# A change to a kernel

A Trainium2 kernel in raw Bass. Each change is traced through the code before it is run; then its result is given, and at the end why.

## The inputs

From the reference program:

~~~python
D_MODEL = 1024
BATCH = 1
SEQ = 256
DEPTH = 2
MEM_LEN = 256
GRID_W = 64
CHUNK = 128
Q_BLOCK = 128
EPS = 1e-6
GM_GROUPS = 4
GM_GROUP_DIM = 128
GM_WIDTH = GM_GROUPS * GM_GROUP_DIM
HEAD_DIM = 64
N_Q_HEADS = 8
N_KV_HEADS = 2
Q_PER_KV = N_Q_HEADS // N_KV_HEADS
ATT_WIDTH = N_Q_HEADS * HEAD_DIM
KV_WIDTH = N_KV_HEADS * HEAD_DIM
ROPE_THETA = 10000.0
MIX_WIDTH = GM_WIDTH + ATT_WIDTH
IN_WIDTH = 2 * GM_WIDTH + ATT_WIDTH + 2 * KV_WIDTH
SPLITS = (GM_WIDTH, 2 * GM_WIDTH, 2 * GM_WIDTH + ATT_WIDTH, 2 * GM_WIDTH + ATT_WIDTH + KV_WIDTH)
X_HEADS = 4
X_HEAD_DIM = D_MODEL // X_HEADS
N_EXPERTS = 16
EC_FACTOR = 2
EXPERT_FF = 1024
RWKV_HEADS = 8
RWKV_HEAD_DIM = 64
RWKV_DIM = RWKV_HEADS * RWKV_HEAD_DIM
DECAY_LORA = 64
ICLR_LORA = 64
GATE_LORA = 128
LNX_EPS = 64e-5
MLA_HEADS = 8
QK_NOPE_DIM = 64
QK_ROPE_DIM = 32
V_HEAD_DIM = 64
Q_LORA_RANK = 256
KV_LORA_RANK = 128
NEG_INF = -1e30
FFN_DIM = 2816
CONV_WIDTH = 3
NORM_EPS = 1e-6
MAX_POS_OFFSET = 1024
def setup_inputs(seed=0):
    out = dict(first_inputs(seed))
    for name, value in second_inputs(seed + 1).items():
        if name != "x":
            out[name + "_2"] = value
    return out
def setup_inputs(seed=0):
    import zlib
    import numpy as np
    out = dict(_drawn_inputs(seed))
    spreads = {}
    factors = {'xattn_norm_g': 4.088,
     'attn_norm_2': 2.767,
     'iclr_base_2': 2.971,
     'lnx_w_2': 6.483,
     'lnx_b_2': 6.608,
     'q_norm_2': 8.0,
     'kv_norm_2': 7.12,
     'conv_b_2': 3.676,
     'final_norm_2': 7.883,
     'ffn_norm_2': 2.969}
    for name, (base, spread) in spreads.items():
        noise = np.random.default_rng([zlib.crc32(name.encode()), seed]).standard_normal(out[name].shape)
        drawn = base * np.exp(spread * noise) if base else spread * noise
        out[name] = jnp.asarray(drawn.astype(out[name].dtype))
    for name, factor in factors.items():
        out[name] = (out[name] * factor).astype(out[name].dtype)
    return out
~~~

## The kernel

This version passes the check below. Parts that the changes do not touch are left out, as marked.

~~~python
import math
import numpy as np
import concourse.bass as bass
from concourse import mybir
from concourse.alu_op_type import AluOpType as ALU
F32 = mybir.dt.float32
F32R = mybir.dt.float32r
I32 = mybir.dt.int32
ACT = mybir.ActivationFunctionType
AX = mybir.AxisListType
P = 128
D = 1024
KD = D // P
T = 256
NT = T // P
L = 2
EPS = 1e-6
BANK = 512
GM_W, GM_G = 512, 4
NQ, NKV, HD = 8, 2, 64
HEADS_QK = NQ + NKV
XH, XD = 4, 256
E, CAP, FF = 16, 32, 1024
RW = 512
PAIRS = RW // P
UNITS = 2 * PAIRS * NT
CH = 32
# ... lines 28 to 35 left out
NF = FFN // P
NUP = NF // 2
LNX_EPS = 64e-5
SLOTS = 6
SLAB = 4096
class Slab:
    def __init__(self, slot, landed, held):
        self.slot, self.landed, self.held = slot, landed, held
# ... lines 44 to 61 left out
PLAN2, LANDED2, HELD2 = ring_plan(
    [(s, 1) for s in (0, 1, 2, 3)] + [(4, 3)] + [(s, 1) for s in (0, 1, 2, 3, 0, 1, 2, 3)] +
    [((4 + i) % SLOTS, 2) for i in range(NUP)] + [((4 + NUP + i) % SLOTS, 1) for i in range(NDN)])
H_OUT2, HALVES2 = 8, 12
W_IN2, W_LAT, W_GATES, W_ORW, W_OMLA, W_OUT2, W_UP, W_DN = 0, 4, 5, 9, 10, 11, 13, 13 + NUP
CONST_COLS = {}
def _const_layout():
    at = 0
# ... lines 70 to 81 left out
        at, width = CONST_COLS[name]
# ... lines 83 to 117 left out
    cols, at = {}, 0
# ... lines 119 to 132 left out
def columns(v):
# ... lines 134 to 165 left out
def group(name, pre=(), first=(), mid=(), second=(), post=()):
    GROUPS[name] = (pre, first, mid, second, post)
# ... lines 168 to 178 left out
    group(n, pre=[(n, c)])
# ... lines 180 to 192 left out
      first=[("h1_rstd", 1), ("k_rstd", 1), ("q_rstd", 1), ("v_rstd", 1), ("br_rstd", 1), ("h2_rstd", 1), ("h3_rstd", 1)],
# ... lines 194 to 196 left out
      first=[("h1_mean", 1), ("k_mean", 1), ("q_mean", 1), ("v_mean", 1), ("br_mean", 1), ("h2_mean", 1), ("h3_mean", 2)],
# ... lines 198 to 200 left out
      second=[("l_norm", 4)])
# ... lines 202 to 209 left out
      second=[("n1_T", 4), ("l_T", 2), ("n2_T", 4)])
group("norm_cols_a", first=[("h1_cols_a", KD), ("br_cols_a", KD), ("h2_cols_a", KD), ("h3_cols_a", 4)],
      second=[("n1_cols_a", KD), ("l_cols", 3), ("n2_cols_a", KD)])
group("norm_cols_d", first=[("h1_cols_d", KD), ("br_cols_d", KD), ("h2_cols_d", KD), ("h3_cols_d", 4)],
      second=[("n1_cols_d", KD), ("n1_whole", 1), ("n2_cols_d", KD)])
# ... lines 215 to 246 left out
    group(n, first=[(n, E)])
# ... lines 248 to 251 left out
    group(n, second=[(n, c)])
group("rw_act", second=[("rw_scaled", 14), ("lora_in", 1), ("lora_sig", 8), ("decays", 3)])
group("rw_dve", second=[("mu_set", 1), ("rw_cols", 14), ("log_w", 1), ("log_c", 4), ("c_less", 1)])
for n, c in (("pair_in", 4), ("tok_T", 8), ("tok_a", 8), ("prod_full", 7), ("prod_masked", 9), ("inv_full", 11), ("inv_a", 5),
             ("inv_d", 6), ("u_full", 2), ("u_rows", 2), ("wu_full", 4), ("wu_a", 2), ("wu_d", 2), ("q_full", 2), ("q_set", 2),
             ("g_full", 1), ("g_set", 1), ("h_full", 1), ("h_set", 1), ("state_full", 2 * (NCH - 2)),
# ... lines 258 to 266 stand in the diff
group("mem_lo", first=[("mem_lo", 1), ("mem_whole", 1)])
group("parts_hi", first=[("w1_hi", HALVES1)], second=[("w2_hi", HALVES2), ("w_hi", 2 * NUP + NF // 2)])
group("parts_lo", first=[("w1_lo", HALVES1)], second=[("w2_lo", HALVES2), ("w_lo", 2 * NUP + NF // 2)])
group("mla_act", second=[("q2_rows", 4), ("kv2_rows", 8), ("qk2_cols_a", 4), ("merged_cols_a", 4)])
group("mla_dve", second=[("qk2_rot", 1), ("qk2_cols_d", 4), ("merged", 4), ("merged_cols_d", 4)])
# ... lines 272 to 290 left out
    def at(self, signal, l, k=None):
        sem, base, per, at, n = self.of[signal]
        k = n if k is None else k
        return sem, l * per + (base + at) + k
    def prev(self, signal, l):
        sem, base, per, at, n = self.of[signal]
# ... lines 297 to 301 left out
def allocate(nc, ctx):
# ... lines 303 to 306 left out
    m.ring = sb("ring", SLOTS, SLAB)
# ... lines 308 to 320 left out
    area_at = -(-nc.sbuf_base // 32) * 32
    m.area = sb("area", AREA)
    m.pos_i = sb("pos_i", NT, dt=I32)
    extra_at = -(-nc.sbuf_base // 32) * 32
    m.extra = sb("extra", SLAB)
    m.ps = ctx.enter_context(nc.psum_tensor("ps", [P, 8, BANK], F32))
# ... lines 327 to 329 left out
    m.at, m.prev = m.s.at, m.s.prev
    def const(name):
        at, width = CONST_COLS[name]
        return m.con[:, at:at + width]
    m.const = const
    m.ident = const("ident")
    def par(cols, name):
        at, width = cols[name]
        return m.par[:, at:at + width]
    m.par1 = lambda name: par(PAR1, name)
    m.par2 = lambda name: par(PAR2, name)
    used = [0]
    def view(*shape, at=None):
        n = int(np.prod(shape))
        if at is not None:
            used[0] = at
        a = m.area[:, used[0]:used[0] + n]
        used[0] += n
        assert used[0] <= AREA, used[0]
        if len(shape) == 1:
            return a
        names = "abcd"[:len(shape)]
        return a.rearrange(f"p ({' '.join(names)}) -> p {' '.join(names)}", **dict(zip(names[1:], shape[1:])))
# ... lines 353 to 378 left out
    m.R, m.K, m.V = view(PAIRS, T, at=0), view(PAIRS, T), view(PAIRS, T)
    m.wa, m.gg = view(T), view(T)
    m.lat = view(NT, LAT)
    after_lat = used[0]
    m.KK, m.A, m.LW, m.C, m.E1 = (view(PAIRS, T) for _ in range(5))
# ... lines 384 to 392 left out
    m.mat["D2"], m.mat["D2T"] = view(UNITS, CH, at=after_lat + 4 * PAIRS * T), view(UNITS, CH)
    m.rb, m.WU = view(UNITS, P, at=after_lat + PAIRS * T), flat.rearrange("p (u n) -> p u n", n=P)
    m.G, m.H = view(PAIRS, NCH, HD, at=after_lat + PAIRS * T), view(PAIRS, NCH, HD, at=14656)
    m.S = view(NCH - 2, PAIRS, HD, at=9536)
    m.QT = m.C
# ... lines 398 to 403 stand in the diff
    m.qmT = view(MH, T, at=after_lat + 5 * PAIRS * T)
# ... lines 405 to 411 stand in the diff
    m.rope_tmp = view(2, NT * PE_D // 2, at=16384)
    m.cb = view(2, 2, T, at=2 * NF * T)
    def over(name, base, at, *shape):
        return nc.alloc_sbuf_tensor_at(name, [P, *shape], F32R, offset=base + 4 * at)
    m.act_hi, m.act_lo = over("act_hi", area_at, 0, NF, T), over("act_lo", area_at, NF * T, NF, T)
    m.hi = over("slab_hi", area_at, 12288, 2, SLAB // 2)
    m.hT_hi1 = over("hT_hi1", area_at, 10240, KD, T)
    m.hT_hi = over("hT_hi", area_at, 16384, KD, T)
    m.n1_hi = over("n1_hi", area_at, after_lat + 5 * PAIRS * T, KD, T)
# ... lines 421 to 426 stand in the diff
    m.fin1 = view(D, at=after_lat + 3 * PAIRS * T)
    m.fin2 = m.hT[:, 0:4, :].rearrange("p k n -> p (k n)")
    return m
def slab(m, slot, k, n):
    return m.ring[:, slot, 0:k * n].rearrange("p (k n) -> p k n", n=n)
def high(m, hi, lo, whole):
    return m.nc.scalar.activation(hi, whole, ACT.Copy)
def low(m, hi, lo, whole):
    return m.nc.vector.tensor_tensor(lo, whole, hi, ALU.subtract)
def act_high_columns(m, act, dst, gain, full, base, done, banks=range(4)):
    for b in banks:
        act.wait_ge(full, base + b + 1)
        for k in (2 * b, 2 * b + 1):
            m.nc.scalar.activation(dst[:, k, :], m.ps[:, b, (k % 2) * T:(k % 2 + 1) * T], ACT.Copy,
                                   scale=gain[:, k:k + 1]).then_inc(done, 1)
def dve_low_columns(m, dve, lo, hi, gain, high_done, base, done, banks=range(4)):
    for b in banks:
        dve.wait_ge(high_done, base + 2 * b + 2)
        for k in (2 * b, 2 * b + 1):
            m.nc.vector.scalar_tensor_tensor(lo[:, k, :], m.ps[:, b, (k % 2) * T:(k % 2 + 1) * T], gain[:, k:k + 1],
                                             hi[:, k, :], ALU.mult, ALU.subtract).then_inc(done, 1)
def exact(m, out, lhs, rhs, start, stop, **options):
    for i, (a, b) in enumerate(((0, 0), (0, 1), (1, 0))):
        ins = m.nc.tensor.matmul(out, lhs[a], rhs[b], start=start and i == 0, stop=stop and i == 2, **options)
        if i == 0:
            first = ins
    return first, ins
def act_squares(m, act, src, junk, sums, scale, done):
    for s, j, c in zip(src, junk, sums):
        m.nc.scalar.activation(j, s, ACT.Square, scale=scale, accum_out=c).then_inc(done, 1)
def pe_columns(m, src, full, banks=range(4), cols=lambda k: slice(k * P, (k + 1) * P), freed=None):
# ... lines 458 to 468 left out
def act_columns(m, act, dst, gain, full, base, done):
    for b in (0, 1):
        act.wait_ge(full, base + b + 1)
        for k in (2 * b, 2 * b + 1):
            m.nc.scalar.activation(dst[:, k, :], m.ps[:, b, (k % 2) * T:(k % 2 + 1) * T], ACT.Copy,
                                   scale=gain[:, k:k + 1]).then_inc(done, 1)
# ... lines 475 to 484 left out
    ins = None
# ... lines 486 to 491 left out
    ins = None
    for i, k in enumerate(ks):
        ins = m.nc.tensor.matmul(out, w[:, k, c:c + P], rhs[:, k, :], start=i == 0, stop=i == len(ks) - 1)
# ... lines 495 to 517 left out
    at = CONST_COLS["eps"][0] + eps
# ... lines 519 to 525 left out
    first, second, sums, out = m.stat[:, 0:2], m.stat[:, 2:4], m.stat[:, 66:68], m.stat[:, 64:66]
# ... lines 527 to 587 left out
    def into_slots(first, names, e, held, parts=2, skipped=0):
# ... lines 589 to 627 left out
    for nh, loaded in ((0, m.s("last_down_half")), (1, m.landed[LAST_SLOT])):
# ... lines 629 to 634 left out
    first, i = ((W_IN1, q // 2) if q < H_OUT else (W_OUT1, q - H_OUT) if q < H_XQ else
                (W_XQ, (q - H_XQ) // 2) if q < H_XV else (W_XV, (q - H_XV) // 2) if q < H_XO else (W_XO, q - H_XO))
    if first == W_IN1:
        i = IN_SLAB[q]
    slot, size = PLAN1[first + i].slot, SLAB // 2
# ... lines 640 to 643 left out
    at = IN_HALF[q] * size if first == W_IN1 else buffer * size if first == W_XV else 0
# ... lines 645 to 653 left out
def tensor_first(m, pe, l):
    nc, ps, at = m.nc, m.ps, m.at
    mm = nc.tensor.matmul
    def weights(i, k=KD, n=BANK):
        landed1(m, pe, l, i)
        return slab(m, PLAN1[i].slot, k, n)
    def used(i):
        return m.free[PLAN1[i].slot]
    def parts(q, n):
        pe.wait_ge(*at("w1_lo", l, q + 1))
        hi, lo = half1(m, q)[1:3]
        return [a if len(a.shape) == 3 else a.rearrange("p (k n) -> p k n", n=n) for a in (hi, lo)]
    def into_residual(first, q0, cols, half_cols, full, next_columns, second_bank_read=None):
        for j in range(4):
            nh, kh = j // 2, j % 2
# ... lines 669 to 686 left out
    columns = (m.hT_hi1, m.hT_lo)
    release = []
    def free_released(ins):
        ins.then_inc(used(release.pop()), 1)
# ... lines 691 to 705 left out
        for half in halves:
# ... lines 707 to 711 left out
        for half in range(2):
            first_columns(m, pe, l, half)
    def qk_columns(b):
        for i in range(2):
            for t in range(NT):
                if b < 2:
                    h = 2 * (2 * b + i)
                    src = m.rot[:, t, h:h + 2, :].rearrange("p a b -> p (a b)")
                else:
                    src = m.kd[:, t, i].rearrange("p a b -> p (a b)")
# ... lines 722 to 836 left out
        for half in range(2):
# ... lines 838 to 887 left out
    nc, ps, at, s = m.nc, m.ps, m.at, m.s
    mm = nc.tensor.matmul
# ... lines 890 to 895 left out
    for half in range(2):
# ... lines 897 to 912 left out
        ins = mm(ps[:, 5, t * E:(t + 1) * E], m.router_rows[:, t * P:(t + 1) * P], m.const("expert_sum"), start=True, stop=True)
# ... lines 914 to 918 left out
        ins = nc.tensor.transpose(ps[0:E, 0, t * P:(t + 1) * P], m.aff[:, t, :], m.ident)
# ... lines 920 to 925 left out
        ins = nc.tensor.transpose(ps[:, 1, t * E:(t + 1) * E], m.slots[0:E, t * P:(t + 1) * P], m.ident[0:E, 0:E])
# ... lines 927 to 948 left out
    def expert(e, first=False, second=False, third=False, last=False):
# ... lines 950 to 1020 left out
        for nh in range(2):
# ... lines 1022 to 1045 left out
    expert(0, first=True)
    expert(1, second=True)
# ... lines 1048 to 1056 left out
def two(bank):
    return bank.rearrange("p (a b) -> p a b", b=T)
S_MAX, S_SUM, S_INV = 128, 144, 160
S_XMAX, S_XSUM, S_XINV = 176, 184, 192
S_RMAX, S_RSUM, S_RINV = 200, 202, 204
S_XSCALE = 224
S_BOTH = 226
def scalar_first(m, act, l):
    nc, ps, at, s = m.nc, m.ps, m.at, m.s
    go = nc.scalar.activation
    col = lambda c: m.stat[:, c:c + 1]
    def high_columns(dst, src, gain):
        return go(dst, src, ACT.Copy, scale=gain)
# ... lines 1070 to 1199 left out
    for half in range(2):
# ... lines 1201 to 1250 left out
    at, s = m.at, m.s
# ... lines 1252 to 1270 left out
        nh, t = i // 2, i % 2
# ... lines 1272 to 1281 left out
        for half in halves:
# ... lines 1283 to 1295 left out
    v, ps, at, s = m.nc.vector, m.ps, m.at, m.s
# ... lines 1297 to 1344 left out
        scale = m.stat[:, 64 + t:65 + t]
# ... lines 1346 to 1368 left out
        ins = v.tensor_copy(m.kd[:, t], m.rot[:, t, NQ:, :].unsqueeze(2).to_broadcast([P, NKV, 2, HD]))
# ... lines 1370 to 1426 left out
    for half in range(2):
# ... lines 1428 to 1435 left out
    v, ps, at, s = m.nc.vector, m.ps, m.at, m.s
# ... lines 1437 to 1480 left out
    v, ps, at, s = m.nc.vector, m.ps, m.at, m.s
# ... lines 1482 to 1517 left out
        ins = v.tensor_scalar(m.onehot[:, t, :], m.const("iota_slot")[:, 0:CAP], m.topc[:, t, bass.ds(e, 1)],
                              m.stat[:, 64 + t:65 + t], ALU.is_equal, ALU.mult)
    ins.then_inc(s("onehot"), 1)
    for t in range(NT):
        ins = v.tensor_scalar(m.gated[:, t, :], m.const("iota_slot"), m.topc[:, t, bass.ds(e, 1)], m.aff[:, t, bass.ds(e, 1)],
                              ALU.is_equal, ALU.mult)
    ins.then_inc(s("gated"), 1)
def vector_experts(m, dve, l):
    v, ps, at, s = m.nc.vector, m.ps, m.at, m.s
# ... lines 1527 to 1593 left out
    every, first, second = slice(0, KD), slice(0, KD // 2), slice(KD // 2, KD)
# ... lines 1595 to 1630 left out
def landed2(m, eng, l, i):
    g = PLAN2[i]
    eng.wait_ge(m.landed[g.slot], l * LANDED2[g.slot] + (L * LANDED1_LAYER[g.slot] + g.landed))
# ... lines 1634 to 1637 left out
def tensor_second(m, pe, l):
    nc, ps, at, s = m.nc, m.ps, m.at, m.s
    mm = nc.tensor.matmul
    release = []
    def landed(i):
        landed2(m, pe, l, i)
    def weights(i, k=KD, n=BANK):
        landed(i)
        return slab(m, PLAN2[i].slot, k, n)
    def used(i):
        return m.free[PLAN2[i].slot]
    def free_released(ins):
        if release:
            ins.then_inc(used(release.pop()), 1)
# ... lines 1652 to 1663 left out
        for half in range(2):
            second_columns(m, pe, l, half)
    columns = (m.n1_hi, m.n1_lo)
# ... lines 1667 to 1672 left out
        for half in range(2):
# ... lines 1674 to 1706 left out
    for t in range(NT):
        tokens = slice(t * P, (t + 1) * P)
# ... lines 1709 to 1728 left out
    for b in range(4):
        rows = slice(64 * (b // 2), 64 * (b // 2) + 64)
        for i in range(2):
            tile = 2 * (b % 2) + i
            ins = mm(half_bank(m, LORA_BANKS[b], i), up[rows, tile * P:(tile + 1) * P], m.wa[rows, :], start=True, stop=True)
        ins.then_inc(s("lora_full"), 1)
# ... lines 1735 to 1756 stand in the diff
    columns = (m.hT_hi, m.hT_lo)
    for j in range(4):
        nh, kh = j // 2, j % 2
# ... lines 1760 to 1797 left out
    for r in range(NF // 2):
# ... lines 1799 to 1802 left out
        for b in order:
            nh, t = b // 2, b % 2
# ... lines 1805 to 1825 left out
        eng.wait_ge(*m.at("h_ffn", l - 1, 2 * half + 2))
# ... lines 1827 to 1836 stand in the diff
    slot = PLAN2[i].slot
    return m.hi[:, (q + l) % 2, :], m.ring_lo[:, slot, half], m.ring[:, slot, half]
def half_bank(m, b, i):
    return m.ps[:, b, i * T:(i + 1) * T]
GATE_FILLS = {}
def _gate_fills():
    at = 0
# ... lines 1844 to 1861 left out
def gate_half(m, j, h):
    slot, half = PLAN2[W_GATES + j].slot, slice(h * (SLAB // 2), (h + 1) * (SLAB // 2))
    room = m.ring_lo[:, PLAN2[W_GATES + 1].slot]
    hi = m.gate_hi[:, :] if (j, h) in ((2, 0), (3, 1)) else room[:, 0:SLAB // 2] if j == 2 else room[:, SLAB // 2:]
    return hi, m.ring_lo[:, slot, half], m.ring[:, slot, half]
def tensor_rwkv(m, pe, l, landed, used):
    nc, ps, at, s, M = m.nc, m.ps, m.at, m.s, m.mat
    mm = nc.tensor.matmul
    tiles = [(p, t) for p in range(PAIRS) for t in range(NT)]
    def wait(signal, k=None):
        pe.wait_ge(*at(signal, l, k))
    def fill(point):
        for i in range(*GATE_FILLS[point]):
            j, t, k = gate_step(i)
            n = 2 * j + t
            out, tokens = ps[:, 6 + t, :], slice(t * P, (t + 1) * P)
# ... lines 1878 to 1905 left out
    def chunks(b, lhs, rhs, within=None):
        for i, (p, t) in enumerate(tiles):
            if within and i == len(tiles) // 2:
                fill(within)
            for c in range(CT):
                tokens = slice(t * P + c * CH, t * P + (c + 1) * CH)
# ... lines 1912 to 1916 left out
    def wide(lhs, rhs, half):
        for i, (p, t) in enumerate(tiles[4 * half:4 * half + 4]):
            tokens = slice(t * P, (t + 1) * P)
# ... lines 1920 to 1935 left out
    for half in range(2):
# ... lines 1937 to 1943 left out
    for half in range(2):
# ... lines 1945 to 1972 left out
    for half in range(2):
# ... lines 1974 to 1992 left out
    for half in range(2):
# ... lines 1994 to 2078 left out
def tensor_mla(m, pe, l, used, free_released):
    nc, ps, at, s = m.nc, m.ps, m.at, m.s
    mm = nc.tensor.matmul
    head_sum = m.const("head_sum")
    def head_sums(b0, src, signal):
        for b in range(2):
            mm(ps[:, b0 + b, :], head_sum, src[:, 2 * b:2 * b + 2, :], start=True, stop=True).then_inc(s(signal), 1)
# ... lines 2086 to 2109 left out
            c0 = (i % 2) * BANK
            mm(out, m.latT[:, 2, t * P:(t + 1) * P], kv_up[:, 0, c0:c0 + BANK], start=True, stop=True).then_inc(s("kv2_full"), 1)
# ... lines 2112 to 2118 stand in the diff
        if b == 2:
            pe.wait_ge(*at("bonus_read", l))
        elif b == 4:
            pe.wait_ge(*at("kv2_rows", l))
        elif b >= 6:
            pe.wait_ge(*at(("qk2_cols_a", "qk2_cols_d")[b % 2], l, 1))
        for i in range(2):
            h = 2 * (b % 4) + i
            for t in range(NT):
                src = (m.qm if b < 4 else m.km)[:, t, h, :]
                ins = nc.tensor.transpose(ps[0:QKD, MLA_BANKS[b], i * T + t * P:i * T + (t + 1) * P], src, m.ident)
# ... lines 2130 to 2141 stand in the diff
        for h in range(MH):
            scores = mla_scores(m, t)
            if h % in_bank == 0:
                mm(scores[:, h:h + in_bank, :].rearrange("p h (k n) -> p h k n", n=P), m.ident_r[:, :],
                   mask.unsqueeze(1).to_broadcast([P, in_bank, t + 1, P]), start=True, stop=False, skip_group_check=True)
# ... lines 2147 to 2150 left out
    pe.wait_ge(*at("gateup_in", l))
    up = m.par2("gate_up")
    def gate_up(b):
        for i in range(2):
# ... lines 2155 to 2160 stand in the diff
        for j, b in enumerate(banks):
            if t == 0 or j % 2 == 0:
# ... lines 2163 to 2171 left out
        for h in range(MH):
            r = (h % 2) * HD
            for kt in range(t + 1):
                ins = mm(ps[r:r + HD, O2_BANKS[t], (h // 2) * P:(h // 2 + 1) * P], m.vm[:, kt, h * HD:(h + 1) * HD], m.pmT[:, h, kt, :],
# ... lines 2176 to 2181 stand in the diff
    dst = (m.qmT, m.kmT)[b // 4]
    return op(dst[0:QKD, 2 * (b % 4):2 * (b % 4) + 2, :], two(m.ps[0:QKD, MLA_BANKS[b], :]), *args)
# ... lines 2184 to 2196 left out
def scalar_second(m, act, l):
    nc, ps, at, s = m.nc, m.ps, m.at, m.s
    go = nc.scalar.activation
    col = lambda c: m.stat[:, c:c + 1]
    def split_in(q):
        landed2(m, act, l, W_IN2 + q // 2)
        if q >= 2:
            act.wait_ge(*at("rw_full", l, q - 1))
        elif l:
            act.wait_ge(*at("down_full", l - 1))
# ... lines 2207 to 2213 stand in the diff
        go(m.factors[:, :], half_bank(m, 3, 0), ACT.Copy).then_inc(s(name + "_spread"), 1)
    act.wait_ge(*at("par2_set", l))
# ... lines 2216 to 2241 left out
    def lat_rows(t):
        act.wait_ge(*at("lat_full", l, t + 1))
        go(m.lat[:, t, :], ps[:, 3 + t, 0:LAT], ACT.Copy, scale=factor_col(m, l, t)).then_inc(s("lat_rows"), 1)
    lat_rows(0)
    for b in range(2):
        act.wait_ge(*at("kk_full", l, b + 1))
        go(m.rs[:, 2 * b:2 * b + 2, :], two(ps[:, 6 + b, :]), ACT.Sqrt, bias=m.const("kk_eps")).then_inc(s("kk_root"), 1)
    act.wait_ge(*at("rw_cols", l, 13))
    go(m.wa[0:64, :], m.wa[0:64, :], ACT.Tanh).then_inc(s("lora_in"), 1)
    for b in range(4):
        act.wait_ge(*at("lora_full", l, b + 1))
        for i in range(2):
            tile = 2 * (b % 2) + i
            go((m.LW, m.A)[b // 2][:, tile, :], half_bank(m, LORA_BANKS[b], i), ACT.Sigmoid,
               bias=m.par2(("decay_base", "iclr_base")[b // 2])[:, tile:tile + 1]).then_inc(s("lora_sig"), 1)
    lat_rows(1)
    act.wait_ge(*at("rw_cols", l))
    go(m.gg, m.gg, ACT.Sigmoid).then_inc(s("gateup_in"), 1)
    act.wait_ge(*at("c_less", l))
    go(m.LW, m.LW, ACT.Exp).then_inc(s("decays"), 1)
    go(m.E1, m.C, ACT.Exp).then_inc(s("decays"), 1)
    act.wait_ge(*at("decays", l, 2))
    go(m.C, m.C, ACT.Exp, scale=-1.0).then_inc(s("decays"), 1)
# ... lines 2265 to 2267 left out
    for t in range(NT):
        for i, part in enumerate((slice(0, QL), slice(QL, QL + KVL))):
# ... lines 2270 to 2276 stand in the diff
        gain = m.par2("q_g")[:, c:c + 1] if c < 2 else m.par2("kv_g")
        go(m.latT[:, c, :], half_bank(m, 2 + c // 2, c % 2), ACT.Copy, scale=gain).then_inc(s("l_cols"), 1)
    for i in range(4):
        t, c0, c1 = i // 2, (0, BANK)[i % 2], (BANK, MH * QKD)[i % 2]
        act.wait_ge(*at("q2_full", l, i + 1))
        go(m.qm[:, t].rearrange("p h d -> p (h d)")[:, c0:c1], ps[:, 2 + i % 2, 0:c1 - c0], ACT.Copy).then_inc(s("q2_rows"), 1)
    for b in range(2):
        act.wait_ge(*at("y_mid", l, b + 1))
# ... lines 2285 to 2291 stand in the diff
        heads = ps[:, 2 + i % 2, :].rearrange("p (h d) -> p h d", d=2 * NOPE)
        half = slice(4 * (i % 2), 4 * (i % 2) + 4)
# ... lines 2294 to 2305 stand in the diff
            mla_prob_columns(m, go, 0, 0, ACT.Copy).then_inc(s("p2_cols_a"), 1)
        act.wait_ge(*at("s2_max", l, i + 1))
# ... lines 2308 to 2321 stand in the diff
        go(m.hT_hi[:, 2 * b:2 * b + 2, :], two(ps[:, b, :]), ACT.Copy).then_inc(s("merged_cols_a"), 1)
    split_out(2, "out3_half")
    split_out(3, "out3_full", 2)
    def split(q):
        if q < 2 * NUP + NF // 2:
# ... lines 2327 to 2334 left out
            high(m, *ffn_half(m, l, q)).then_inc(s("w_hi"), 1)
# ... lines 2336 to 2339 left out
    for j in range(NUP):
# ... lines 2341 to 2346 left out
        for c in range(2):
            f = 2 * j + c
            go(m.cb[:, j % 2, c, :], half_bank(m, up_bank(j, 0), c), ACT.Identity, bias=m.par2("conv_b")[:, f:f + 1],
               scale=m.par2("conv_w")[:, 2 * NF + f:2 * NF + f + 1]).then_inc(s("up_base"), 1)
# ... lines 2351 to 2360 left out
def scalar_lead2(m, act, l, part=None):
    if part == 0:
        act.wait_ge(*m.at("w_in2_lead_rows", 0))
        high(m, *lead2_rows(m, 0)).then_inc(m.s("lead2_hi"), 1)
# ... lines 2365 to 2368 left out
    high(m, *(half2(m, l, 0) if part is None else lead2_rows(m, 1))).then_inc(m.s("w2_hi"), 1)
# ... lines 2370 to 2374 left out
def mla_prob_columns(m, op, t, j, *args):
# ... lines 2376 to 2382 stand in the diff
    def wait(signal, k=None):
# ... lines 2384 to 2391 left out
    def tokens(k, dst):
        for half in range(2):
            wait("tok_T", k + half + 1)
            go(dst[:, 2 * half:2 * half + 2, :], two(ps[:, 4 + half, :]), ACT.Copy).then_inc(s("tok_a"), 1)
    def block(k, name, b):
        wait("inv_full", k)
        go(M[name], ps[:, b, :].rearrange("p (u s) -> p u s", s=CH), ACT.Copy).then_inc(s("inv_a"), 1)
# ... lines 2399 to 2413 left out
    high(m, *gate_half(m, 2, 1)).then_inc(s("gate_hi"), 1)
    landed2(m, act, l, W_GATES + 3)
    high(m, *gate_half(m, 3, 0)).then_inc(s("gate_hi"), 1)
# ... lines 2417 to 2423 left out
    high(m, *gate_half(m, 3, 1)).then_inc(s("gate_hi"), 1)
    gate_rows("close")
    rb = m.rb.rearrange("p (h u) n -> p h u n", h=2)
    for half in range(2):
        wait("tok_T", 7 + half)
        src = ps[:, (0, 3)[half], :].rearrange("p (u h n) -> p h u n", h=2, n=HD)
# ... lines 2430 to 2433 left out
    for h in range(2):
        wait("u_full", h + 1)
        go(rb[:, h, :, HD:], ps[:, 4 + h, :].rearrange("p (u n) -> p u n", n=HD), ACT.Copy).then_inc(s("u_rows"), 1)
    gate_rows("wu")
# ... lines 2438 to 2443 stand in the diff
    if l:
# ... lines 2445 to 2454 left out
def vector_rope(m, dve):
# ... lines 2456 to 2460 left out
    dve.drain()
    for t in range(NT):
        v.tensor_scalar(sin[:, t * PE_D // 2:(t + 1) * PE_D // 2], m.const("freq"), pos[:, t:t + 1], None, ALU.mult)
    dve.drain()
    magic = 1.5 * 2.0 ** 23
    v.tensor_scalar(turns, sin, 1.0 / (2 * math.pi), None, ALU.mult)
    for step in (magic, -magic):
        dve.drain()
# ... lines 2469 to 2485 left out
def vector_second(m, dve, l):
    v, ps, at, s = m.nc.vector, m.ps, m.at, m.s
    stt = v.scalar_tensor_tensor
    def split_in(q):
        vector_split2(m, dve, l, q)
# ... lines 2491 to 2513 left out
    for q, banks in SHIFT_ORDER:
# ... lines 2515 to 2526 left out
        if q == 7:
            dve.wait_ge(*at("rw_cols", l, 8))
            v.tensor_tensor(m.KK, m.K, tiles_bc(m.par2("k_k")), ALU.mult)
            dve.drain()
# ... lines 2531 to 2533 left out
    dve.drain()
    v.tensor_tensor(m.KK, m.KK, m.rs, ALU.mult).then_inc(s("kk_unit"), 1)
    dve.wait_ge(*at("lora_sig", l, 4))
    v.tensor_scalar(m.LW, m.LW, -math.exp(-0.5), None, ALU.mult).then_inc(s("log_w"), 1)
    dve.wait_ge(*at("log_w", l))
    for i in range(PAIRS):
        v.tensor_tensor_scan(m.C[:, i, :], m.const("scan"), m.LW[:, i, :], 0.0, ALU.mult, ALU.add).then_inc(s("log_c"), 1)
    dve.wait_ge(*at("log_c", l))
    v.tensor_tensor(m.LW, m.C, m.LW, ALU.subtract).then_inc(s("c_less"), 1)
# ... lines 2543 to 2545 left out
    dve.drain()
    stt(m.K, m.sq, 1.0, m.K, ALU.add, ALU.mult)
    v.tensor_tensor(m.A, m.KK, m.A, ALU.mult)
    dve.drain()
    dve.wait_ge(*at("decays", l))
    dve.wait_ge(*at("lat_rows", l))
# ... lines 2552 to 2559 stand in the diff
        dve.wait_ge(*at("br2_full", l, 4 + i + 1))
        for j in range(2):
            v.tensor_tensor(m.m1[:, j, :], m.sg[:, t, j * D + nh * BANK:j * D + (nh + 1) * BANK], ps[:, 4 * j + i, :], ALU.mult)
        dve.drain()
        v.tensor_tensor(m.xn[:, t, nh * BANK:(nh + 1) * BANK], m.m1[:, 0, :], m.m1[:, 1, :], ALU.add).then_inc(s("merged"), 1)
        dve.drain()
    for b in range(4):
# ... lines 2567 to 2572 stand in the diff
    def split(q):
        if q < 2 * NUP + NF // 2:
            dve.wait_ge(*at("w_hi", l, q + 1))
            low(m, *ffn_half(m, l, q)).then_inc(s("w_lo"), 1)
# ... lines 2577 to 2620 left out
    for i, b in enumerate(DOWN_ORDER[l]):
        nh, t = b // 2, b % 2
# ... lines 2623 to 2627 left out
def vector_split2(m, dve, l, q):
    dve.wait_ge(*m.at("w2_hi", l, q + 1))
    low(m, *half2(m, l, q)).then_inc(m.s("w2_lo"), 1)
# ... lines 2631 to 2637 left out
def vector_rwkv(m, dve, l):
    v, ps, at, s, M = m.nc.vector, m.ps, m.at, m.s, m.mat
    tt, stt = v.tensor_tensor, v.scalar_tensor_tensor
    def wait(signal, k=None):
# ... lines 2642 to 2696 left out
    tt(M["DT"], bank(2), M["DT"], ALU.add).then_inc(s("inv_d"), 1)
    wait("gate_hi", 5)
    low(m, *gate_half(m, 3, 1)).then_inc(s("gate_lo"), 1)
# ... lines 2700 to 2704 left out
    for g in range(2):
        wait("q_full", g + 1)
        rr = m.C[:, 2 * g:2 * g + 2, :]
        tt(rr, two(ps[:, 4 + g, :]), rr, ALU.add).then_inc(s("q_set"), 1)
# ... lines 2709 to 2715 left out
    for c in range(CT):
        ins = tt(chunk(m.G, c), inner(c), m.const("eye64").unsqueeze(1).to_broadcast(tall), ALU.add)
    ins.then_inc(s("g_set"), 1)
    wait("l_rstd")
    for t in range(NT):
# ... lines 2721 to 2726 stand in the diff
    ins.then_inc(s("h_set"), 1)
    wait("h_set")
# ... lines 2729 to 2735 left out
    for g in range(2):
        wait("y_full", g + 1)
        v.tensor_copy(m.y[:, 2 * g:2 * g + 2, :], two(ps[:, 4 + g, :])).then_inc(s("y_cols"), 1)
# ... lines 2739 to 2758 stand in the diff
    for b in range(2):
        dve.wait_ge(*at("gn_full", l, b + 1))
        yb = m.y[:, 2 * b:2 * b + 2, :]
        v.scalar_tensor_tensor(yb, two(ps[:, b, :]), -1.0 / HD, yb, ALU.mult, ALU.add).then_inc(s("y_mid"), 1)
    tt(m.A, m.R, m.K, ALU.mult)
    dve.drain()
    tt(m.A, m.A, tiles_bc(m.par2("r_k")), ALU.mult).then_inc(s("bonus_in"), 1)
    pe_part = slice(NOPE, QKD)
    v.tensor_copy(m.qm[:, :, MH, pe_part], m.lat[:, :, QL + KVL:])
    dve.drain()
# ... lines 2769 to 2775 left out
    dve.drain()
    tt(x1, tmp[0], tmp[1], ALU.subtract)
    tt(x2, tmp[2], tmp[3], ALU.add)
    dve.drain()
    v.tensor_copy(m.km[:, :, :, pe_part], m.qm[:, :, MH, pe_part].unsqueeze(2).to_broadcast([P, NT, MH, PE_D]))\
# ... lines 2781 to 2789 stand in the diff
        mx = m.stat[:, S_MAX + MH * t + h0:S_MAX + MH * t + h1]
        v.tensor_reduce(mx, mla_scores(m, t)[:, h0:h1, :], axis=AX.X, op=ALU.max)
        dve.drain()
        v.tensor_scalar(mx, mx, -QKD ** -0.5, None, ALU.mult).then_inc(s("s2_max"), 1)
    def normalise(i):
# ... lines 2795 to 2798 left out
        dve.drain()
        rows = m.pm[t][:, h0:h1, 0:(t + 1) * P]
        tt(rows, rows, bc(inv, (t + 1) * P), ALU.mult).then_inc(s("p2_rows"), 1)
# ... lines 2802 to 2811 left out
    dve.wait_ge(*at("o2_full", l, 1))
    for j in (2, 3):
# ... lines 2814 to 2821 stand in the diff
        act_squares(m, act, [m.x[:, t, :]], [m.xn[:, t, :]], [m.stat[:, t:t + 1]], D ** -0.5, m.s("f2_sq"))
def gpsimd_end(m, pool):
    pool.wait_ge(*m.at("up_act", L - 1))
    pool.dma_start(m.fin2, m.d["fix"][:, 2 * KD + D:2 * KD + 2 * D]).then_inc(m.s("fin2_loaded"), 16)
    at = CONST_COLS["eps"][0]
    for t in range(NT):
        out = m.stat[:, 66 + t:67 + t]
        pool.wait_ge(*m.at("f2_sq", 0, t + 1))
        m.nc.gpsimd.tensor_tensor(out, m.stat[:, t:t + 1], m.con[:, at:at + 1], ALU.add).then_inc(m.s("f2_mean"), 1)
        pool.wait_ge(*m.at("f2_mean", 0, t + 1))
        m.nc.gpsimd.tensor_tensor(out, out, m.const("neg_half"), ALU.pow).then_inc(m.s("f2_rstd"), 1)
# ... lines 2833 to 2900 left out
~~~

## The check

Each version is built for the chip and then run in the instruction-level simulator with its race detector on. The run must end, and the outputs must be finite and agree with the reference within bounds. A version can fail by a data race, a semaphore race, a deadlock, NaN or inf, wrong values, a read of memory that it has not written, or a refusal by the build. The simulator fills memory that was never written with NaN and refuses most reads of bytes that still belong to an earlier tile. The race detector takes semaphore waits and drains, with what follows from them, as order. Queue order serves between TensorE's matmuls and transposes, except in the row-tile case below; on another engine it does not order a compute instruction's write after an earlier compute instruction's read, whatever the distance. It also counts as data races, when nothing orders them, two engines on one PSUM bank and 32-partition quadrant, reads included; two matmuls from different row tiles of one tiling mode into one bank and quadrant; and two Pool instructions in which different Q7 cores both read or both write the same 16 partitions, the cores being counted from each operand's start partition. A wait on an engine's compute instruction covers its earlier compute instructions. Most reads of SBUF or PSUM bytes last written under another tensor's name are refused, padding included.

## Change 1, to the kernel above

~~~diff
--- before.py
+++ after.py
@@ -258,9 +258,14 @@
              ("state_set", 2 * (NCH - 2)), ("y_full", 2), ("y_cols", 2), ("gates_full", 2 * PAIRS), ("gates_sig", 2 * PAIRS),
              ("gate_hi", 5), ("gate_lo", 5), ("gates_half", 1)):
     group(n, second=[(n, c)])
-group("gn_pe", second=[("gn_full", 2), ("bonus_full", 2), ("var_full", 2), ("gateup_full", 2)])
-group("gn_act", second=[("gateup_in", 1), ("gn_sq", 2), ("mask_set", 3), ("gn_var", 2), ("gn_root", 2)])
-group("gn_dve", second=[("y_mid", 2), ("bonus_in", 1), ("bonus_read", 1), ("ya_cols", 2)])
+group("gn_pe", second=[("gn_full", 2), ("bonus_full", 2), ("var_full", 1), ("gn_wide", 2), ("gateup_full", 2)])
+group("gn_act", second=[("gateup_in", 1), ("gn_sq", 2), ("mask_set", 4), ("gn_root", 1), ("gn_rows", 2), ("y_scaled", PAIRS),
+                        ("ya_hi", 2)])
+group("gn_dve", second=[("y_mid", 2), ("bonus_in", 1), ("bonus_read", 1), ("gn_inv", 1), ("y_unit", 1), ("ya_rows", 2),
+                        ("ya_cols", 2)])
+group("o2_hi", second=[("o2_hi", NT)])
+group("branch_hi", second=[("branch_hi", 4)])
+group("branch_lo", second=[("branch_lo", 4)])
 group("mla_pe", second=[("q2_full", 4), ("kv2_full", 4), ("qk2_T", 8), ("br2_full", 8), ("merged_T", 4), ("out3_half", 1), ("up_full", 2 * NUP), ("dn_half", NF // 2 - 1)])
 group("half_pe", first=[("half_used", 7)])
 group("mem_hi", first=[("mem_hi", 1)])
@@ -398,6 +403,7 @@
     m.ends = view(PAIRS, NCH, at=3072)
     m.lat_junk = flat[:, D:]
     m.yaT = m.V
+    m.of_head = view(2 * PAIRS, HD, at=512)
     m.qm, m.km, m.vm = view(NT, MH + 1, QKD, at=11584), view(NT, MH, QKD), view(NT, RW)
     m.latT = view(3, T, at=16704)
     m.pe_tmp = view(4, NT * (MH + 1) * PE_D // 2, at=9536)
@@ -405,7 +411,6 @@
     m.kmT = m.xn[:, :, :].rearrange("p t (h b) -> p (t h) b", b=T)
     m.pm = (view(MH, P, at=after_lat + 2 * PAIRS * T), m.hT[:, :, :])
     m.pmT = m.xn[:, :, :].rearrange("p t (h k b) -> p (t h) k b", k=2, b=P)
-    m.o2T = m.K
     m.sg = m.ring[:, SG_SLOT].rearrange("p (t n) -> p t n", t=NT)
     m.m1 = view(2, BANK, at=after_lat + PAIRS * T)
     m.diag1, m.diag2 = view(NT, P, at=11584), view(NT, P, at=2 * NF * T)
@@ -421,6 +426,11 @@
     m.n1_lo = over("n1_lo", area_at, after_lat + PAIRS * T, KD, T)
     m.gate_hi = over("gate_hi", extra_at, 0, SLAB // 2)
     m.ident_r, m.causal_r = over("ident_r", area_at, 0, P), over("causal_r", area_at, P, 2, P)
+    m.out_hi = over("out_hi", extra_at, SLAB // 2, SLAB // 2)
+    m.branch_hi = (over("omla_hi0", area_at, 16384, SLAB // 2), over("omla_hi1", extra_at, 0, SLAB // 2),
+                   over("orw_hi0", area_at, after_lat + 5 * PAIRS * T, SLAB // 2))
+    m.o2_hi, m.o2_lo = over("o2_hi", area_at, after_lat + 2 * PAIRS * T, PAIRS, T), over("o2_lo", area_at, PAIRS * T, PAIRS, T)
+    m.ya_hi, m.ya_lo = over("ya_hi", area_at, after_lat + 3 * PAIRS * T, PAIRS, T), over("ya_lo", area_at, 2 * PAIRS * T, PAIRS, T)
     m.hT_lo = over("hT_lo", hT_at, 0, KD, T)
     m.mem_hi, m.mem_lo = over("mem_hi", xn_at, 0, KD, T), over("mem_lo", area_at, 0, KD, T)
     m.ring_lo = over("ring_lo", ring_at, 0, SLOTS, SLAB)
@@ -1735,22 +1745,29 @@
     tensor_rwkv(m, pe, l, landed, used)
     release.extend((W_GATES + PAIRS - 1, W_GATES, W_GATES + 1))
     tensor_mla(m, pe, l, used, free_released)
-    pe.wait_ge(*at("o2_cols", l, 1))
-    for j, src in ((1, m.o2T), (0, m.yaT)):
-        if j == 0:
-            pe.wait_ge(*at("ya_cols", l))
-        w = weights((W_ORW, W_OMLA)[j], 4, D)
-        for i in ((0, 2, 1, 3), range(4))[1 - j]:
-            nh, t = i // 2, i % 2
-            if j == 1 and i % 2 == 1 and nh == 0:
-                pe.wait_ge(*at("o2_cols", l))
-            for k in range(4):
-                ins = mm(ps[:, 4 * j + i, :], src[:, k, t * P:(t + 1) * P], w[:, k, nh * BANK:(nh + 1) * BANK],
-                         start=k == 0, stop=k == 3)
-                if k == 0:
-                    free_released(ins)
+    def branch(j, h, i, columns):
+        nh, t = i // 2, i % 2
+        w = [a.rearrange("p (k n) -> p k n", n=D) for a in branch_half(m, l, 2 * (1 - j) + h)[:2]]
+        for k in range(2):
+            first, ins = exact(m, ps[:, 4 * j + i, :], [a[:, 2 * h + k, t * P:(t + 1) * P] for a in columns],
+                               [a[:, k, nh * BANK:(nh + 1) * BANK] for a in w], h == 0 and k == 0, h == 1 and k == 1)
+            free_released(first)
+        if h == 1:
             ins.then_inc(s("br2_full"), 1)
-        release.append((W_ORW, W_OMLA)[j])
+    for h in range(2):
+        pe.wait_ge(*at("branch_lo", l, h + 1))
+        for i in (0, 2, 1, 3):
+            if h == 0 and i < NT:
+                pe.wait_ge(*at("o2_cols", l, i + 1))
+            branch(1, h, i, (m.o2_hi, m.o2_lo))
+    release.append(W_OMLA)
+    pe.wait_ge(*at("branch_lo", l, 3))
+    pe.wait_ge(*at("ya_cols", l))
+    for h, i in ((0, 0), (0, 1), (1, 0), (1, 1), (0, 2), (1, 2), (0, 3), (1, 3)):
+        if h == 1 and i == 0:
+            pe.wait_ge(*at("branch_lo", l, 4))
+        branch(0, h, i, (m.ya_hi, m.ya_lo))
+    release.append(W_ORW)
     for half in range(2):
         pe.wait_ge(*at("merged", l, 2 * (half + 1)))
         pe_columns(m, m.xn, s("merged_T"), (2 * half, 2 * half + 1))
@@ -1827,10 +1844,17 @@
 def half2(m, l, q):
     if q >= H_OUT2:
         slot, half = PLAN2[W_OUT2 + (q - H_OUT2) // 2].slot, slice(q % 2 * (SLAB // 2), (q % 2 + 1) * (SLAB // 2))
-        return m.hi[:, (q + l) % 2], m.ring_lo[:, slot, half], m.ring[:, slot, half]
+        hi = m.out_hi[:, :] if q == H_OUT2 else m.hi[:, (q + l) % 2]
+        return hi, m.ring_lo[:, slot, half], m.ring[:, slot, half]
     slot, half = PLAN2[W_IN2 + q // 2].slot, slice(q % 2 * T, (q % 2 + 1) * T)
     cut = lambda a: a[:, slot, :].rearrange("p (k n) -> p k n", k=KD)[:, :, half]
     return m.hi[:, (q + l) % 2].rearrange("p (k n) -> p k n", k=KD), cut(m.ring_lo), cut(m.ring)
+BRANCH_HALVES = ((W_OMLA, 0), (W_OMLA, 1), (W_ORW, 0), (W_ORW, 1))
+def branch_half(m, l, n):
+    i, h = BRANCH_HALVES[n]
+    slot, half = PLAN2[i].slot, slice(h * (SLAB // 2), (h + 1) * (SLAB // 2))
+    hi = m.branch_hi[n][:, :] if n < len(m.branch_hi) else m.hi[:, (H_OUT2 + l) % 2]
+    return hi, m.ring_lo[:, slot, half], m.ring[:, slot, half]
 def ffn_half(m, l, q):
     i = W_UP + q // 2
     half = slice(q % 2 * (SLAB // 2), (q % 2 + 1) * (SLAB // 2))
@@ -2112,7 +2136,9 @@
     pe.wait_ge(*at("bonus_in", l))
     head_sums(4, m.A, "bonus_full")
     pe.wait_ge(*at("gn_sq", l))
-    head_sums(0, m.LW, "var_full")
+    for p in range(PAIRS):
+        ins = mm(ps[CH * p:CH * p + CH, 0, 0:T], head_sum[:, HD - CH // 2:HD + CH // 2], m.LW[:, p, :], start=True, stop=True)
+    ins.then_inc(s("var_full"), 1)
     pe.wait_ge(*at("qk2_rot", l))
     pe.wait_ge(*at("gates_sig", l))
     for b in range(8):
@@ -2130,12 +2156,17 @@
                 if b == 0 and i == 0 and t == 0:
                     ins.then_inc(used(W_LAT), 1)
         ins.then_inc(s("qk2_T"), 1)
-    pe.wait_ge(*at("qk2_cols_a", l, 2))
-    mm(ps[:, MLA_BANKS[2], :], head_sum, m.const("scan").unsqueeze(1).to_broadcast([P, 2, T]), start=True, stop=True)
+    pe.wait_ge(*at("mask_set", l))
+    pe.wait_ge(*at("gn_inv", l))
+    pe.wait_ge(*at("qk2_cols_a", l, 3))
+    pe.wait_ge(*at("qk2_cols_d", l, 3))
+    for p in range(PAIRS):
+        ins = mm(half_bank(m, GN_BANKS[p // 2], p % 2), m.of_head[:, 2 * p:2 * p + 2, :].rearrange("p h d -> p (h d)"), m.C[:, 0, :], start=True, stop=True)
+        if p % 2:
+            ins.then_inc(s("gn_wide"), 1)
     pe.wait_ge(*at("qk2_cols_a", l))
     pe.wait_ge(*at("qk2_cols_d", l))
     pe.wait_ge(*at("mask_set", l))
-    pe.wait_ge(*at("gn_var", l))
     for t in range(NT):
         n = (t + 1) * P
         mask, in_bank = m.causal_r[:, 1 - t:, :], BANK // n
@@ -2155,6 +2186,7 @@
             tile = 2 * b + i
             ins = mm(half_bank(m, GATE_UP_BANKS[b], i), up[:, tile * P:(tile + 1) * P], m.gg, start=True, stop=True)
         ins.then_inc(s("gateup_full"), 1)
+    pe.wait_ge(*at("gn_rows", l))
     for t in range(NT):
         banks = (2, 3) if t == 0 else (4, 5, 6, 7)
         n = MH // len(banks)
@@ -2176,6 +2208,7 @@
                          start=kt == 0, stop=kt == t)
         ins.then_inc(s("o2_full"), 1)
 O2_BANKS = (0, 3)
+GN_BANKS = (2, 3)
 GATE_UP_BANKS = (1, 2)
 MLA_BANKS = (6, 7, 4, 5, 2, 3, 6, 7)
 def mla_columns(m, op, b, *args):
@@ -2207,7 +2240,8 @@
         high(m, *half2(m, l, q)).then_inc(s("w2_hi"), 1)
     def split_out(q, *buffer_used):
         landed2(m, act, l, W_OUT2 + q // 2)
-        act.wait_ge(*at(buffer_used[0], l, *buffer_used[1:]))
+        if buffer_used:
+            act.wait_ge(*at(buffer_used[0], l, *buffer_used[1:]))
         high(m, *half2(m, l, H_OUT2 + q)).then_inc(s("w2_hi"), 1)
     def spread(name):
         act.wait_ge(*at(name + "_factors", l))
@@ -2270,7 +2304,7 @@
             n = part.stop - part.start
             go(junk[:, t * (QL + KVL) + part.start:t * (QL + KVL) + part.stop], m.lat[:, t, part], ACT.Square,
                scale=n ** -0.5, accum_out=col(10 + 2 * t + i)).then_inc(s("l_sq"), 1)
-    scalar_rwkv(m, act, l)
+    scalar_rwkv(m, act, l, lambda: split_out(0))
     for c in range(3):
         if c != 1:
             act.wait_ge(*at("l_T", l, c // 2 + 1))
@@ -2285,7 +2319,8 @@
         go(m.LW[:, 2 * b:2 * b + 2, :], m.y[:, 2 * b:2 * b + 2, :], ACT.Square, scale=HD ** -0.5).then_inc(s("gn_sq"), 1)
     act.wait_ge(*at("bonus_in", l))
     for dst, src, scale in ((m.ident_r[:, :], m.ident, 1.0), (m.causal_r[:, 0, :], m.ident, 0.0),
-                            (m.causal_r[:, 1, :], m.const("causal"), 1.0)):
+                            (m.causal_r[:, 1, :], m.const("causal"), 1.0),
+                            (m.of_head, m.ident[:, 0:P:CH // 2].unsqueeze(2).to_broadcast([P, 2 * PAIRS, HD]), 1.0)):
         go(dst, src, ACT.Copy, scale=scale).then_inc(s("mask_set"), 1)
     for i in range(4):
         act.wait_ge(*at("kv2_full", l, i + 1))
@@ -2294,12 +2329,18 @@
         go(m.km[:, i // 2, half, 0:NOPE], heads[:, :, 0:NOPE], ACT.Copy).then_inc(s("kv2_rows"), 1)
         go(m.vm[:, i // 2, (i % 2) * 256:(i % 2 + 1) * 256].rearrange("p (h d) -> p h d", d=NOPE), heads[:, :, NOPE:], ACT.Copy)\
             .then_inc(s("kv2_rows"), 1)
+    def split_branch(n):
+        landed2(m, act, l, BRANCH_HALVES[n][0])
+        high(m, *branch_half(m, l, n)).then_inc(s("branch_hi"), 1)
+    act.wait_ge(*at("var_full", l))
+    go(m.C[:, 0, :], half_bank(m, 0, 0), ACT.Sqrt, bias=m.const("lnx_eps")).then_inc(s("gn_root"), 1)
+    split_branch(0)
     for b in range(0, 8, 2):
         act.wait_ge(*at("qk2_T", l, b + 1))
         mla_columns(m, go, b, ACT.Copy).then_inc(s("qk2_cols_a"), 1)
     for b in range(2):
-        act.wait_ge(*at("var_full", l, b + 1))
-        go(m.C[:, 2 * b:2 * b + 2, :], two(ps[:, b, :]), ACT.Copy).then_inc(s("gn_var"), 1)
+        act.wait_ge(*at("gn_wide", l, b + 1))
+        go(m.A[:, 2 * b:2 * b + 2, :], two(ps[:, GN_BANKS[b], :]), ACT.Copy).then_inc(s("gn_rows"), 1)
     for i, (t, h0, h1) in enumerate(mla_parts()):
         if i == 3:
             act.wait_ge(*at("p2_T", l, 1))
@@ -2308,14 +2349,24 @@
         for h in range(h0, h1):
             go(m.pm[t][:, h, 0:(t + 1) * P], mla_scores(m, t)[:, h, :], ACT.Exp, bias=col(S_MAX + MH * t + h), scale=QKD ** -0.5,
                accum_out=col(S_SUM + MH * t + h)).then_inc(s("s2_exp"), 1)
-    act.wait_ge(*at("o2_full", l, 1))
+    def o2_high(t):
+        act.wait_ge(*at("o2_full", l, t + 1))
+        go(m.o2_hi[:, :, t * P:(t + 1) * P], ps[:, O2_BANKS[t], :].rearrange("p (i b) -> p i b", b=P), ACT.Copy).then_inc(s("o2_hi"), 1)
+    o2_high(0)
     for j in range(2):
         act.wait_ge(*at("p2_T", l, 3 + j))
         mla_prob_columns(m, go, 1, j, ACT.Copy).then_inc(s("p2_cols_a"), 1)
-    act.wait_ge(*at("gn_var", l))
+    split_branch(1)
+    o2_high(1)
+    act.wait_ge(*at("y_unit", l))
+    for i in range(PAIRS):
+        go(m.y[:, i, :], m.y[:, i, :], ACT.Identity, scale=m.par2("lnx_w")[:, i:i + 1], bias=m.par2("lnx_b")[:, i:i + 1])\
+            .then_inc(s("y_scaled"), 1)
+    split_branch(2)
+    split_branch(3)
     for b in range(2):
-        go(m.C[:, 2 * b:2 * b + 2, :], m.C[:, 2 * b:2 * b + 2, :], ACT.Sqrt, bias=m.const("lnx_eps")).then_inc(s("gn_root"), 1)
-    split_out(0, "o2_full")
+        act.wait_ge(*at("ya_rows", l, b + 1))
+        go(m.ya_hi[:, 2 * b:2 * b + 2, :], m.yaT[:, 2 * b:2 * b + 2, :], ACT.Copy).then_inc(s("ya_hi"), 1)
     split_out(1, "o2_full")
     for b in range(4):
         act.wait_ge(*at("merged_T", l, b + 1))
@@ -2376,7 +2427,7 @@
     n = (4, 2)[t]
     src = m.ps[:, (2, 4)[t] + j, :].rearrange("p (h k b) -> p h k b", h=n, b=P)
     return op(m.pmT[:, n * j:n * j + n, 0:t + 1, :], src, *args)
-def scalar_rwkv(m, act, l):
+def scalar_rwkv(m, act, l, split_first_out):
     ps, at, s, M = m.ps, m.at, m.s, m.mat
     go = m.nc.scalar.activation
     rows = [0]
@@ -2438,6 +2489,7 @@
     for b in (0, 2):
         wait("wu_full", b + 1)
         go(m.WU[:, 4 * b:4 * b + 4, :], ps[:, b, :].rearrange("p (u n) -> p u n", n=P), ACT.Copy).then_inc(s("wu_a"), 1)
+    split_first_out()
     gate_rows("rest")
 def gpsimd_second(m, pool, l):
     at, s = m.at, m.s
@@ -2552,8 +2604,6 @@
     vector_rwkv(m, dve, l)
     vector_mla(m, dve, l)
     vector_rwkv_out(m, dve, l)
-    split_in(H_OUT2)
-    split_in(H_OUT2 + 1)
     dve.wait_ge(*at("gates_sig", l))
     for i in range(4):
         nh, t = i // 2, i % 2
@@ -2567,6 +2617,7 @@
         dve.wait_ge(*at("merged_cols_a", l, b + 1))
         two_k = slice(2 * b, 2 * b + 2)
         v.tensor_tensor(m.hT_lo[:, two_k, :], two(ps[:, b, :]), m.hT_hi[:, two_k, :], ALU.subtract).then_inc(s("merged_cols_d"), 1)
+    split_in(H_OUT2 + 1)
     split_in(H_OUT2 + 2)
     add_into_x(m, dve, *at("out3_full", l, 0), s("h_mixed"), (0,))
     split_in(H_OUT2 + 3)
@@ -2721,6 +2772,7 @@
         for i, part in enumerate((slice(0, QL), slice(QL, QL + KVL))):
             c = 74 + 2 * t + i
             v.tensor_scalar(m.lat[:, t, part], m.lat[:, t, part], m.stat[:, c:c + 1], None, ALU.mult).then_inc(s("l_norm"), 1)
+    vector_split2(m, dve, l, H_OUT2)
     wait("h_full")
     for c in range(CT):
         ins = tt(chunk(m.H, c), inner(c), ends[:, :, c].unsqueeze(2).to_broadcast(tall), ALU.mult)
@@ -2739,20 +2791,21 @@
 def vector_rwkv_out(m, dve, l):
     v, ps, at, s = m.nc.vector, m.ps, m.at, m.s
     tt = v.tensor_tensor
-    for b in range(2):
-        dve.wait_ge(*at("gn_root", l, b + 1))
-        v.reciprocal(m.C[:, 2 * b:2 * b + 2, :], m.C[:, 2 * b:2 * b + 2, :])
-    dve.drain()
-    tt(m.y, m.y, m.C, ALU.mult)
-    dve.drain()
-    for i in range(PAIRS):
-        v.tensor_scalar(m.y[:, i, :], m.y[:, i, :], m.par2("lnx_w")[:, i:i + 1], m.par2("lnx_b")[:, i:i + 1], ALU.mult, ALU.add)
-    dve.drain()
+    dve.wait_ge(*at("y_scaled", l))
     tt(m.y, m.y, m.E1, ALU.add)
     dve.drain()
     for b in range(2):
         dve.wait_ge(*at("gateup_full", l, b + 1))
-        tt(m.yaT[:, 2 * b:2 * b + 2, :], m.y[:, 2 * b:2 * b + 2, :], two(ps[:, GATE_UP_BANKS[b], :]), ALU.mult).then_inc(s("ya_cols"), 1)
+        tt(m.yaT[:, 2 * b:2 * b + 2, :], m.y[:, 2 * b:2 * b + 2, :], two(ps[:, GATE_UP_BANKS[b], :]), ALU.mult).then_inc(s("ya_rows"), 1)
+    vector_split_branch(m, dve, l, 2)
+    for b in range(2):
+        dve.wait_ge(*at("ya_hi", l, b + 1))
+        tt(m.ya_lo[:, 2 * b:2 * b + 2, :], m.yaT[:, 2 * b:2 * b + 2, :], m.ya_hi[:, 2 * b:2 * b + 2, :], ALU.subtract)\
+            .then_inc(s("ya_cols"), 1)
+    vector_split_branch(m, dve, l, 3)
+def vector_split_branch(m, dve, l, n):
+    dve.wait_ge(*m.at("branch_hi", l, n + 1))
+    low(m, *branch_half(m, l, n)).then_inc(m.s("branch_lo"), 1)
 def vector_mla(m, dve, l):
     v, ps, at, s = m.nc.vector, m.ps, m.at, m.s
     tt = v.tensor_tensor
@@ -2781,9 +2834,12 @@
         .then_inc(s("qk2_rot"), 1)
     dve.wait_ge(*at("bonus_full", l))
     tt(m.E1, ps[:, 4:6, :].rearrange("p b (a n) -> p (b a) n", n=T), m.V, ALU.mult).then_inc(s("bonus_read"), 1)
+    dve.wait_ge(*at("gn_root", l))
+    v.reciprocal(m.C[:, 0, :], m.C[:, 0, :]).then_inc(s("gn_inv"), 1)
     for b in range(1, 8, 2):
         dve.wait_ge(*at("qk2_T", l, b + 1))
         mla_columns(m, v.tensor_copy, b).then_inc(s("qk2_cols_d"), 1)
+    vector_split_branch(m, dve, l, 0)
     def maximum(i):
         t, h0, h1 = mla_parts()[i]
         dve.wait_ge(*at("s2_full", l, i + 1))
@@ -2814,8 +2870,14 @@
         dve.wait_ge(*at("p2_T", l, 3 + j))
         mla_prob_columns(m, v.tensor_copy, 1, j).then_inc(s("p2_cols_d"), 1)
     for t in range(NT):
-        dve.wait_ge(*at("o2_full", l, t + 1))
-        v.tensor_copy(m.o2T[:, :, t * P:(t + 1) * P], ps[:, O2_BANKS[t], :].rearrange("p (i b) -> p i b", b=P)).then_inc(s("o2_cols"), 1)
+        tokens = slice(t * P, (t + 1) * P)
+        dve.wait_ge(*at("o2_hi", l, t + 1))
+        tt(m.o2_lo[:, :, tokens], ps[:, O2_BANKS[t], :].rearrange("p (i b) -> p i b", b=P), m.o2_hi[:, :, tokens], ALU.subtract)\
+            .then_inc(s("o2_cols"), 1)
+        if t == 0:
+            dve.wait_ge(*at("gn_rows", l))
+            tt(m.y, m.y, m.A, ALU.mult).then_inc(s("y_unit"), 1)
+    vector_split_branch(m, dve, l, 1)
 def scalar_end(m, act):
     for t in range(NT):
         act.wait_ge(*m.at("h_ffn", L - 1, 2 * t + 2))
~~~

### Trace

1. The hunks in order.
 - Groups: `var_full` 2→1, `mask_set` 3→4, with new `gn_wide`, `gn_rows`, `y_scaled`, `ya_hi`, `gn_inv`, `y_unit`, `ya_rows`, `o2_hi`, `branch_hi`, `branch_lo`.
 - Views: `of_head` at 512, `out_hi`, three `branch_hi` buffers, `o2_hi/lo`, `ya_hi/lo`; `o2T` goes.
 - TensorE: split branch products; `half2` and `branch_half`; variance in bank 0 as four 32-row outputs; `gn_wide` in banks 2, 3; a `gn_rows` wait.
 - ScalarE: `split_out(0)` moves into `scalar_rwkv`; fourth `mask_set`; root, branch splits, `o2_high`, scaling, `ya_hi`.
 - VectorE: two output splits move; narrow reciprocal; `y_unit`; low parts.

2. Do the signals of a group rise in the declared order? `at` adds fixed offsets, so they must.
 - TensorE issues gn, bonus, var, wide, gateup: offsets 0, 2, 4, 5, 7.
 - ScalarE issues `gateup_in`, `gn_sq`, four `mask_set`, `gn_root`, two `gn_rows`, four `y_scaled`, two `ya_hi`: 1+2+4+1+2+4+2 = 16.
 - VectorE issues `y_mid` 2, then `bonus_in`, `bonus_read`, `gn_inv`, `y_unit`, then `ya_rows` 2 and `ya_cols` 2.
 All three match the lists.

3. Is the narrow variance right? `head_sum[:, 48:80]` takes 16 columns of each head of a pair.
 - p=0 writes rows 0–31 and p=3 writes rows 96–127. Row 32p holds head 2p, and row 32p+16 holds head 2p+1.
 - `ident[:, 0:P:16]` has 8 columns, broadcast to [128, 8, 64], so `of_head[q,h,:]` is 1 only at q=16h. The wide product for pair p therefore selects rows 32p and 32p+16.
 - All 128 rows of `C[:,0,:]` are written by the root, so no NaN multiplies a zero.
 The Trainium skill's TensorE page allows output starts of 0/32/64/96, each its own column tile, and its PSUM page clears written bits per quadrant. Four starts in one bank do not disturb each other.

4. Banks of the new products.
 - Bank 0: `y_mid` has read it before `gn_sq`. The root reads it after `var_full`. Scores come after the `gn_inv` wait, which follows `gn_root`.
 - Banks 2, 3: these are `MLA_BANKS[4]` and `[5]`. The waits `qk2_cols_a` 3 and `qk2_cols_d` 3 cover exactly b=4 and b=5. The next printed writers there follow the `gn_rows` wait.
 - The `mla_scores` banks are left out; the printed lines show no clash.

5. `of_head` occupies 512..1024 inside `R`. Could `R` still be read? `bonus_in` is raised by the instruction after the drain that follows `m.R * m.K`, and ScalarE waits for it. `causal_r` ends at 384. It is written and read as `area`, so the name agrees, and TensorE waits for all four `mask_set`.

6. The overlays, with after_lat = 3072+512+832 = 4416.
 - `omla_hi0`, 16384..18432, covers `latT` (16704..17472). ScalarE has waited for `q2_full` 4 and `kv2_full` 4, so the readers are finished.
 - `omla_hi1` lies on `gate_hi`; ScalarE has by then waited for `p2_T`, which is behind the gate products on TensorE.
 - `orw_hi0`, 9536..11584, covers `qmT`; it follows `o2_full` 2.
 - Half 3 uses `hi[l%2]`: 12288 in layer 0, 14336 in layer 1. It lies over `qm`/`km`/`vm`, also dead after `o2_full` 2. `split_out(1)` takes the other half, and `split_out(2)` reuses this one after `out3_half`.
 - `o2_hi` covers `pm[0]` at 6464; transposes of `pm[0]` precede `o2_full` 1.
 - `ya_hi` covers `C`, whose last reader `gn_wide` is complete through `gn_rows`.
 None collides on the printed lines. Where `m.y` lies is left out.

7. `ya_lo` at 2048 is `yaT` itself. The subtraction is at equal addresses and follows `ya_hi`, ScalarE's read. TensorE reads `ya_lo` under that name. `o2_lo` at 1024 sits on `K`, where `o2T` was.

8. The y chain. `gn_rows` writes `A` after `gn_wide`, behind the bonus product that read `A`. VectorE waits `gn_rows`, multiplies, raises `y_unit`; ScalarE scales four tiles in place; VectorE waits `y_scaled`, which is its fourth. The removed drains are replaced by these waits. `m1` reuses `A` later, ordered through `y_scaled`.

9. Branch accumulation. For j=1, h=0 starts banks 4, 6, 5, 7 and h=1 ends them. `exact` starts only on the first of its products with k=0, h=0, and stops on the third with k=1, h=1. i=0 and i=1 wait `o2_cols` 1 and 2. For j=0, banks 0–3 follow `ya_cols`, hence VectorE's reads of banks 0 and 3 (`o2_lo`) and of 1 and 2 (gate-up). h=1, i=0 waits `branch_lo` 4. Weights cut as [2, 1024] match `2*h+k`.

10. Does a cycle arise between ScalarE and VectorE? ScalarE splits halves 2 and 3 before waiting `ya_rows`; VectorE raises `ya_rows` before waiting `branch_hi` 3. `gn_root` needs only `var_full`, issued ahead of the key transposes, and `gn_inv` precedes `qk2_cols_d`. No cycle here.

11. Early `split_out(0)`: it waits for slot 2, last held by `W_GATES + 2`. That slab is not in `release.extend((W_GATES + PAIRS - 1, W_GATES, W_GATES + 1))`, so its release belongs inside `tensor_rwkv`. If one queue loaded in plan order, `W_ORW` (slot 0), freed only in `tensor_mla`, would stand ahead of it, and ScalarE would stall before `gate_rows("rest")`. Would that hang? The load issue lines are left out, so this stays open. The same holds for `split_branch(0)`: the calls of `free_released` in `tensor_mla` are unseen.

12. `out_hi`, 2048..4096 of `extra`, is beside `gate_hi`, within the 4096 slab. `w2_hi` still rises 8 then 9; VectorE takes half 8 after `l_norm` and half 9 after the merged columns, both behind ScalarE's matching split. TensorE's `w2_lo` counts keep their order.

13. Weighing. No printed line yields a fault. The remaining doubt is a deadlock through the unseen load order at the early `split_out(0)`. The riskiest new access is half 3's write into `hi` over `vm`, closed by `act.wait_ge(*at("o2_full", l, t + 1))` with t=1. The forecast is a pass.

Verdict before the run: it passes the check (chance of passing: 70 in 100).

### Result

The version passed the check. It also gave the right result on a Trainium2 chip.

## Why change 1 passed

A near version failed with a data race:

~~~text
RaceCondition: Single-core race (core 0)
WRITE(o2_hi_63) without proper synchronization with prior op READ(o2_hi_63) which is PE instruction #6248, but this WRITE is only synchronized with PE instructions through #6234.
Prior Instruction I-9380 :  PE Matmult out=[dt.float32@ps_set+2560:[[4096, 128], [1, 512]]] in=[dt.float32r@ring_lo_70_set+4096:[[24576, 128], [1, 512]], dt.float32r@o2_hi_63_set+128:[[1024, 128], [1, 128]]] start_tensor_calc=False stop_tensor_calc=False tile_size=(128, 128) tile_position=(0, 0) 
[cut]
~~~

From that version to this one:

~~~diff
--- before.py
+++ after.py
@@ -1758,6 +1758,6 @@
         pe.wait_ge(*at("branch_lo", l, h + 1))
         for i in (0, 2, 1, 3):
-            if h == 0 and i % 2 == i // 2:
-                pe.wait_ge(*at("o2_cols", l, i % 2 + 1))
+            if h == 0 and i < NT:
+                pe.wait_ge(*at("o2_cols", l, i + 1))
             branch(1, h, i, (m.o2_hi, m.o2_lo))
     release.append(W_OMLA)
~~~

The easiest place to break is TensorE's first reads of `m.o2_hi` and `m.o2_lo` in the W_OMLA product. The loop `for i in (0, 2, 1, 3)` takes token tile t = i % 2, so tile 1 first appears at i=1, the third trip. `if h == 0 and i < NT:` waits `o2_cols` 1 before i=0 and 2 before i=1. VectorE raises each count after waiting `o2_hi`, so it covers ScalarE's write and its own `o2_lo`. No later trip needs a new wait.

The near version tested `i % 2 == i // 2`, true only for i=0 and i=3. Its i=1 trip read tile 1 unguarded. The message fits: output `ps_set+2560` is bank 5 (2560/512), which is 4*1+1, so i=1; `o2_hi_63_set+128` is k=0, t=1; `ring_lo_70_set+4096` is slot 1, where W_OMLA lies, first half. The refused WRITE is likely `o2_high(1)`, whose `o2_full` wait would explain why it is ordered only through #6234 while the read is #6248.

The rule is the check's: waits and drains count as order. The pass in the simulator and the correct chip run are separate results. The near version on a chip is not run; its early matmul would probably use stale bytes.

The trace in hindsight. Step 9 decided the case: "i=0 and i=1 wait `o2_cols` 1 and 2" is the condition that the near version lacked. Step 13 named another riskiest access, half 3's write over `vm`, closed by `o2_full` 2; that closure is sound. The result settles the doubts that step 11 left on omitted load-issue lines: the early `split_out(0)` and `split_branch(0)` did not deadlock. Step 4's unseen `mla_scores` banks and step 6's unseen place of `m.y` brought no reported conflict.

To carry over. When a matmul loop visits token tiles in a permuted order, list the tile each trip reads and check that the wait for a tile stands before the first trip that reads it, here i=1 rather than i=3.
